# A change to a kernel

A Trainium2 kernel in Tile. Each change is traced through the code before it is run; then its result is given, and at the end why.

## The inputs

From the reference program:

~~~python
D_MODEL = 1024
BATCH = 1
SEQ = 1024
DEPTH = 1
GRID_W = 64
CTX_LEN = 256
LRU_WIDTH = 1280
LRU_BLOCKS = 16
LRU_BLOCK = LRU_WIDTH // LRU_BLOCKS
LRU_CONV = 4
LRU_C = 8.0
RWKV_HEAD = 64
RWKV_WIDTH = 1024
RWKV_HEADS = RWKV_WIDTH // RWKV_HEAD
LORA_W = 64
LORA_A = 64
LORA_G = 160
RWKV_IN = 3 * RWKV_WIDTH + 2 * LORA_W + 2 * LORA_A + LORA_G
N_IN = 2 * LRU_WIDTH + RWKV_IN + 2 * D_MODEL
D_FF = ((8 * D_MODEL // 3 + 255) // 256) * 256
RMS_EPS = 1e-6
GN_EPS = 64e-5
L2_EPS = 1e-12
kernel_name = 'hybrid_rglru_rwkv7_prefix_block'
~~~

The reference program's inputs, by name, type and shape:

~~~text
x: float32 [1, 1024, 1024]
c: float32 [1, 1024]
ctx: float32 [1, 256, 1024]
c_ctx: float32 [1024]
norm_mix_g: float32 [1, 1024]
norm_ffn_g: float32 [1, 1024]
w_mod: float32 [1, 1024, 6144]
b_mod: float32 [1, 6144]
w_in: float32 [1, 1024, 8096]
lru_conv_w: float32 [1, 2, 4, 1280]
lru_conv_b: float32 [1, 2, 1280]
lru_wa: float32 [1, 2, 16, 80, 80]
lru_ba: float32 [1, 2, 1280]
lru_wx: float32 [1, 2, 16, 80, 80]
lru_bx: float32 [1, 2, 1280]
lru_lambda: float32 [1, 2, 1280]
w_o_lru: float32 [1, 1280, 1024]
rwkv_mu: float32 [1, 2, 3488]
rwkv_w0: float32 [1, 2, 1024]
rwkv_w2: float32 [1, 2, 64, 1024]
rwkv_a0: float32 [1, 2, 1024]
rwkv_a2: float32 [1, 2, 64, 1024]
rwkv_g2: float32 [1, 160, 1024]
rwkv_k_k: float32 [1, 1024]
rwkv_k_a: float32 [1, 1024]
rwkv_r_k: float32 [1, 16, 64]
rwkv_ln_g: float32 [1, 1024]
rwkv_ln_b: float32 [1, 1024]
w_o_rwkv: float32 [1, 1024, 1024]
w_out: float32 [1, 1024, 1024]
w_ffn_in: float32 [1, 1024, 5632]
w_ffn_out: float32 [1, 2816, 1024]
norm_final_g: float32 [1024]
~~~

## The kernel

This version passes the check below. Parts that the changes do not touch are left out, as marked.

~~~python
import math
from contextlib import ExitStack
import concourse.bass as bass
import concourse.tile as tile
from concourse import mybir
from concourse._compat import with_exitstack
F32 = mybir.dt.float32
F32R = mybir.dt.float32r
AF = mybir.ActivationFunctionType
ALU = mybir.AluOpType
AX = mybir.AxisListType
PSUM = bass.MemoryType.PSUM
DRAM = bass.MemoryType.DRAM
P = 128
D = 1024
KD = D // P
SEQ = 1024
CTX = 256
T = SEQ + CTX
GRID_W = 64
ROWS = SEQ // GRID_W
LRU = 1280
LBLK = 16
LB = 80
NH = 16
NU = 2 * NH
NSTEP = T // 32
DFF = 2816
KF = DFF // P
LORA_G2 = 32
C0 = math.exp(-0.5)
NEGC0 = -C0
RMS_EPS = 1e-6
GN_EPS = 64e-5
L2_EPS = 1e-12
SEGS = ((0, 512), (512, 512), (1024, 256))
UX0, UY0, R0, K0, V0, WD0, AD0, GD0, GL0, GR0 = 0, 10, 20, 28, 36, 44, 45, 46, 47, 55
NOSYNC = mybir.DependencyInfo(mybir.DependencyClass.NoSync, mybir.DependencyReason.DATA)
class Ctx:
    act_last = None
    def act(self, *a, **b):
        ins = self.nc.scalar.activation(*a, **b).ins
        if self.act_last is not None:
            self.tc.add_manual_dep(ins, self.act_last, NOSYNC, reason="table order")
        self.act_last = ins.name
def bcast(ap, axis, n):
    a = ap.unsqueeze(axis)
    shape = list(a.shape)
    shape[axis] = n
    return a.to_broadcast(shape)
def split(nc, hi, lo, src, eng=None):
    if eng is None:
        nc.scalar.copy(hi, src)
    else:
        eng.tensor_copy(hi, src)
    nc.vector.tensor_tensor(lo, src, hi.bitcast(F32), ALU.subtract)
def load_split(k, src, n, tag):
    nc = k.nc
    raw = k.wpool.tile([P, n], F32, name="wraw_" + tag, tag="wraw", bufs=k.wbufs[0])
    nc.sync.dma_start(raw, src)
    hi = k.wpool.tile([P, n], F32R, name="whi_" + tag, tag="whi", bufs=k.wbufs[1])
    lo = k.wpool.tile([P, n], F32R, name="wlo_" + tag, tag="wlo", bufs=k.wbufs[1])
    split(nc, hi, lo, raw)
    return hi, lo
def mm3(nc, out, wh, wl, xh, xl, first, last):
    nc.tensor.matmul(out, wh, xh, start=first, stop=False)
    nc.tensor.matmul(out, wh, xl, start=False, stop=False)
    nc.tensor.matmul(out, wl, xh, start=False, stop=last)
def rstd_all(k, pool, psum, src, n, tag, bufs=2):
    nc = k.nc
    sq = pool.tile([P, KD, n], F32, name="sq_" + tag, tag="sq", bufs=bufs)
    nc.scalar.activation(sq, src, AF.Square)
    ss = psum.tile([P, 512], F32, name="ss_" + tag, tag="ss", bufs=2)
    for kk in range(KD):
        nc.tensor.matmul(ss[:, 0:n], k.ones, sq[:, kk], start=(kk == 0), stop=(kk == KD - 1))
    rt = pool.tile([P, n], F32, name="rt_" + tag, tag="rt", bufs=2)
    nc.scalar.activation(rt, ss[:, 0:n], AF.Sqrt, bias=k.eps_rms, scale=1.0 / D)
    rs = pool.tile([P, n], F32, name="rs_" + tag, tag="rstd", bufs=5)
    nc.vector.reciprocal(rs, rt)
    return rs
def modulated(k, pool, src, rs, n, gs, sh, hi, lo, tag):
    nc = k.nc
    for kk in range(KD):
        t = pool.tile([P, n], F32, name=f"mt_{tag}_{kk}", tag="mt", bufs=4)
        nc.vector.scalar_tensor_tensor(t, src[:, kk], gs[:, kk:kk + 1], rs, ALU.mult, ALU.mult)
        nc.scalar.activation(hi[:, kk], t, AF.Identity, bias=sh[:, kk:kk + 1])
        nc.vector.scalar_tensor_tensor(lo[:, kk], t, sh[:, kk:kk + 1], hi[:, kk].bitcast(F32), ALU.add, ALU.subtract)
def adaln_pe(k, pool, psum, t, cs):
    nc = k.nc
    wm = pool.tile([P, 2, D], F32, name=f"wm{t}", tag="wm", bufs=2)
    nc.sync.dma_start(wm, k.A["w_mod"][t:t + 2].rearrange("t p f -> p t f"))
    ps = psum.tile([P, 2, 2], F32, name=f"psmod{t}", tag="psmod", bufs=2)
    for i in range(2):
        for kk in range(KD):
            nc.tensor.matmul(ps[:, i], wm[:, i, kk * P:(kk + 1) * P], k.csil[:, kk], start=(kk == 0), stop=(kk == KD - 1))
    nc.vector.tensor_tensor(k.modv[:, t:t + 2], ps, bcast(k.bmod[:, t:t + 2], 2, 2), ALU.add)
def adaln_dve(k, pool, csb, t, cs, n=2):
    nc = k.nc
    wm = pool.tile([P, n, D], F32, name=f"wmt{t}", tag="wmt", bufs=2 if n > 1 else 1)
    nc.sync.dma_start(wm, k.A["w_modT"][t - 8:t - 8 + n].rearrange("t p f -> p t f"))
    for i in range(n):
        for c in cs:
            scr = wm[:, i]
            if c < len(cs) - 1:
                scr = pool.tile([P, D], F32, name=f"scr{t}_{i}_{c}", tag="scr", bufs=1)
            nc.vector.scalar_tensor_tensor(scr, wm[:, i], 1.0, csb[:, c], ALU.mult, ALU.mult, accum_out=k.modv[:, t + i, c:c + 1])
    for c in cs:
        nc.vector.tensor_tensor(k.modv[:, t:t + n, c], k.modv[:, t:t + n, c], k.bmod[:, t:t + n], ALU.add)
def silu_rows(k, pool, n):
    csb = pool.tile([P, n, D], F32, name="csb")
    k.nc.sync.dma_start(csb, bcast(k.A["c_rows"][0:n], 0, P))
    k.nc.scalar.activation(csb, csb, AF.Silu)
    return csb
def small(k, name, shape, pool=None):
    t = (pool or k.cpool).tile(shape, F32, name="c_" + name)
    k.nc.sync.dma_start(t, k.A[name])
    return t
def phase0(k):
    nc, A = k.nc, k.A
    cc = small(k, "c2", [P, KD, 2])
    k.bmod = small(k, "b_mod", [P, 48])
    k.gmix = small(k, "norm_mix_g", [P, KD])
    k.ident = small(k, "ident", [P, P])
    k.gffn = small(k, "norm_ffn_g", [P, KD])
    k.gfin = small(k, "norm_final_g", [P, KD])
    k.ones = k.cpool.tile([P, P], F32, name="ones")
    nc.gpsimd.memset(k.ones, 1.0)
    k.eps_rms = k.cpool.tile([P, 1], F32, name="eps_rms")
    nc.gpsimd.memset(k.eps_rms, RMS_EPS)
    k.csil = k.cpool.tile([P, KD, 2], F32, name="csil")
    nc.scalar.activation(k.csil, cc, AF.Silu)
    k.modv = k.cpool.tile([P, 48, 2], F32, name="modv")
def phase0_h(k):
    nc, A = k.nc, k.A
    with k.tc.tile_pool(name="p0", bufs=1) as pool, k.tc.tile_pool(name="ps0", bufs=1, space=PSUM) as ps:
        csb = silu_rows(k, pool, 2)
        xs, rs = [], []
        for s in range(5):
            xt = pool.tile([P, KD, 256], F32, name=f"xt{s}")
            nc.sync.dma_start(xt, A["ctxT"] if s == 4 else A["xT"][:, :, s * 256:(s + 1) * 256])
            xs.append(xt)
            if s < 4:
                adaln_pe(k, pool, ps, 2 * s, (0, 1))
                adaln_dve(k, pool, csb, 8 + 2 * s, (0, 1))
        for s in range(5):
            rs.append(rstd_all(k, pool, ps, xs[s], 256, f"x{s}", 1))
        gs = k.cpool.tile([P, 2, KD], F32, name="gs_mix")
        sh = k.cpool.tile([P, 2, KD], F32, name="sh_mix")
        for c in range(2):
            nc.vector.scalar_tensor_tensor(gs[:, c], k.modv[:, 8:16, c], 1.0, k.gmix, ALU.add, ALU.mult)
            nc.vector.tensor_copy(sh[:, c], k.modv[:, 0:8, c])
        for s in range(5):
            o, c = s * 256, s // 4
            modulated(k, pool, xs[s], rs[s], 256, gs[:, c], sh[:, c], k.hhi[:, :, o:o + 256], k.hlo[:, :, o:o + 256], f"x{s}")
def inproj(k, m, ps, has_ctx, mt=P, src=None):
    nc = k.nc
    src = k.A["w_in"][m] if src is None else src
    outs = [(ps.tile([P, 512], F32, name=f"pin{m}_{c}", tag="in", bufs=k.inbufs)[0:mt, 0:w], c, w) for c, w in SEGS[0:3 if has_ctx else 2]]
    for f in range(2):
        n = KD // 2 * mt
        raw = k.wpool.tile([P, n], F32, name=f"wraw{m}_{f}", tag="wraw", bufs=2)
        nc.sync.dma_start(raw, src[:, f * n:(f + 1) * n])
        hi = k.wpool.tile([P, n], F32R, name=f"whi{m}_{f}", tag="whi", bufs=2)
        lo = k.wpool.tile([P, n], F32R, name=f"wlo{m}_{f}", tag="wlo", bufs=2)
        split(nc, hi, lo, raw)
        for o, c, w in outs:
            for kk in range(4):
                kg = f * 4 + kk
                mm3(nc, o, hi[:, kk * mt:(kk + 1) * mt], lo[:, kk * mt:(kk + 1) * mt],
                    k.hhi[:, kg, c:c + w], k.hlo[:, kg, c:c + w], kg == 0, kg == KD - 1)
    return outs
def phase_ux(k):
    nc = k.nc
    k.inbufs = 3
    with k.tc.tile_pool(name="pux", bufs=1) as pool, k.tc.tile_pool(name="psux", bufs=2, space=PSUM) as ps, \
            k.tc.tile_pool(name="pl1", bufs=1) as k.lpool1, k.tc.tile_pool(name="plru", bufs=4) as lp:
        lru_consts(k)
        mu_consts(k)
        bg = lru_blocks(k, lp, ps)
        done = 0
        for m in range(10):
            outs = inproj(k, UX0 + m, ps, True)
            u = pool.tile([P, T], F32, name=f"ux{m}", tag="ux")
            ul = u[:, 0:SEQ].rearrange("p (r c) -> p r c", c=GRID_W)
            for q in range(2):
                nc.scalar.copy(ul[:, :, 32 * q:32 * q + 32], outs[q][0].rearrange("p (c r) -> p r c", r=ROWS))
            nc.scalar.copy(u[:, SEQ:T], outs[2][0])
            nc.sync.dma_start(k.ux_d[m * P:(m + 1) * P, :], u)
            while done < 1 + 11 * (m * P // LB - 1):
                prio_next(k, bg, 400)
                done += 1
        fill = plain(k, pool, ps)
        for q in range(NFILL):
            next(fill)
            while done < 11 * 13 + 44 * (q + 1) // NFILL:
                prio_next(k, bg, 400)
                done += 1
            if q % 2 == 1 and q // 2 < KD:
                outs = inproj(k, V0 + q // 2, ps, True)
                with k.tc.high_priority(offset=1500):
                    zv = shift(k, pool, outs, V0 + q // 2 - R0, P, "ux")
                v_rows(k, pool, ps, zv, q // 2)
        for _ in bg:
            pass
NFILL = 16
def plain(k, pool, ps, start=0):
    jobs = [(UY0 + i, k.uy_d, i) for i in range(10)]
    jobs += [(GL0 + i, k.gl_d, i) for i in range(8)] + [(GR0 + i, k.gr_d, i) for i in range(8)]
    for m, dst, i in jobs[start:]:
        for o, c, w in inproj(k, m, ps, False):
            u = pool.tile([P, 512], F32, name=f"ev{m}_{c}", tag="ev", bufs=1)
            k.nc.scalar.copy(u, o)
            k.nc.sync.dma_start(dst[i * P:(i + 1) * P, c:c + w], u)
        yield
def prio_next(k, g, off):
    with k.tc.high_priority(offset=off):
        next(g, None)
def lru_consts(k):
    nc = k.nc
    n = [LB, LBLK, 2]
    k.lcw = small(k, "lru_conv_w", [LB, LBLK, 2, 4], k.lpool1)
    k.lcb = small(k, "lru_conv_b", n, k.lpool1)
    k.lba = small(k, "lru_ba", n, k.lpool1)
    k.lbx = small(k, "lru_bx", n, k.lpool1)
    lam = small(k, "lru_lambda", n, k.lpool1)
    w = [k.lpool1.tile(n, F32, name=f"lt{i}") for i in range(5)]
    ab, e, s, s2, p = w
    nc.scalar.activation(ab, lam, AF.Abs)
    nc.scalar.activation(e, ab, AF.Exp, scale=-1.0)
    nc.vector.tensor_scalar(s, e, 2.0, None, ALU.add)
    nc.vector.reciprocal(s2, s)
    nc.vector.tensor_tensor(s, e, s2, ALU.mult)
    nc.vector.tensor_tensor(s2, s, s, ALU.mult)
    nc.vector.memset(p, 1.0 / 17.0)
    for j in range(7, -1, -1):
        nc.vector.tensor_tensor(p, p, s2, ALU.mult)
        nc.vector.tensor_scalar(p, p, 1.0 / (2 * j + 1), None, ALU.add)
    nc.vector.tensor_tensor(p, p, s, ALU.mult)
    nc.vector.tensor_scalar(ab, lam, -1.0, 0.0, ALU.mult, ALU.max)
    k.cpos = k.lpool1.tile(n, F32, name="cpos")
    nc.vector.scalar_tensor_tensor(k.cpos, p, 2.0, ab, ALU.mult, ALU.add)
    nc.vector.tensor_scalar(k.cpos, k.cpos, 8.0, None, ALU.mult)
    k.cneg = k.lpool1.tile(n, F32, name="cneg")
    nc.vector.tensor_scalar(k.cneg, k.cpos, -1.0, None, ALU.mult)
UPAD = 3 + CTX + 3 + SEQ + 3
UQ = CTX + 3 + SEQ
LGB = (3, 4, 4, 6)
def lru_blocks(k, pool, ps):
    nc = k.nc
    ups = [k.lpool1.tile([LB, UPAD], F32, name=f"upad{i}") for i in range(2)]
    for u in ups:
        nc.gpsimd.memset(u[:, 0:3], 0.0)
        nc.gpsimd.memset(u[:, 3 + CTX:6 + CTX], 0.0)
        nc.gpsimd.memset(u[:, UPAD - 3:UPAD], 0.0)
    def load(n):
        up = ups[n % 2]
        rows = slice(n * LB, (n + 1) * LB)
        nc.sync.dma_start(up[:, 3:3 + CTX], k.ux_d[rows, SEQ:T])
        nc.sync.dma_start(up[:, 6 + CTX:6 + CTX + SEQ], k.ux_d[rows, 0:SEQ])
        gw = pool.tile([LB, 2, 2, LB], F32, name=f"gw{n}", tag="gw", bufs=2)
        nc.sync.dma_start(gw, k.A["lru_w"][n])
        return up, gw
    def conv(n):
        up, gw = load(n)
        out = []
        for d in range(2):
            xc = pool.tile([LB, UQ], F32, name=f"lxc{n}_{d}", tag="lxc", bufs=LGB[3])
            tap = lambda j: up[:, j:j + UQ] if d == 0 else up[:, 6 - j:6 - j + UQ]
            nc.scalar.activation(xc, tap(3), AF.Identity, bias=k.lcb[:, n, d:d + 1], scale=k.lcw[:, n, d, 3:4])
            for j in range(3):
                nc.vector.scalar_tensor_tensor(xc, tap(j), k.lcw[:, n, d, j:j + 1], xc, ALU.mult, ALU.add)
            out.append([xc, gw])
        return out
    k.act_last = None
    act = k.act
    prev = None
    nxt = conv(0)
    yield
    for n in range(LBLK + 1):
        cur, nxt = nxt, None
        if n + 1 < LBLK:
            nxt = conv(n + 1)
            yield
        if n < LBLK:
            gw = cur[0][1]
            sc = lambda v, d: v[:, n, d:d + 1]
            st = lambda nm, d, b: pool.tile([LB, UQ], F32, name=f"{nm}{n}_{d}", tag=nm, bufs=b)
            cur = [[cur[d][0], st("lg0", d, LGB[0]), st("lg1", d, LGB[1]), st("la", d, LGB[2])] for d in range(2)]
            for d in range(2):
                for g in range(2):
                    t = cur[d][1 + g]
                    for o, w in ((0, 1024), (1024, UQ - 1024)):
                        pg = ps.tile([LB, 1024], F32, name=f"pg{n}_{d}_{g}_{o}", tag="pg", bufs=2)
                        for q in range(0, w, 512):
                            e = min(512, w - q)
                            nc.tensor.matmul(pg[:, q:q + e], gw[:, g, d], cur[d][0][:, o + q:o + q + e], start=True, stop=True)
                        act(t[:, o:o + w], pg[:, 0:w], AF.Sigmoid, bias=sc(k.lba if g == 0 else k.lbx, d))
                    yield
            for d in range(2):
                xc, r, gi, a = cur[d]
                act(a, r, AF.Exp, scale=sc(k.cneg, d))
                act(r, r, AF.Tanh, scale=sc(k.cpos, d))
                nc.gpsimd.tensor_tensor(gi, gi, xc, ALU.mult)
                nc.gpsimd.tensor_tensor(xc, a, a, ALU.mult)
                nc.vector.scalar_tensor_tensor(xc, xc, 1.0, r, ALU.add, ALU.mult)
                yield
        if prev is not None:
            for d in range(2):
                act(prev[d][0], prev[d][0], AF.Sqrt)
            yield
            for d in range(2):
                s, _, gi, a = prev[d]
                h = a
                nc.vector.tensor_tensor(s, s, gi, ALU.mult)
                c0, l0 = slice(0, CTX), slice(CTX + 3, UQ)
                if d == 0:
                    nc.vector.tensor_tensor_scan(h[:, c0], a[:, c0], s[:, c0], 0.0, ALU.mult, ALU.add)
                    nc.vector.tensor_tensor_scan(h[:, l0], a[:, l0], s[:, l0], h[:, CTX - 1:CTX], ALU.mult, ALU.add)
                else:
                    rv = lambda v, q: v[:, q][:, ::-1]
                    nc.vector.tensor_tensor_scan(rv(h, c0), rv(a, c0), rv(s, c0), 0.0, ALU.mult, ALU.add)
                    nc.vector.tensor_tensor_scan(rv(h, l0), rv(a, l0), rv(s, l0), h[:, 0:1], ALU.mult, ALU.add)
                yield
            ho = prev[0][0]
            v = lambda h: h[:, CTX + 3:UQ].rearrange("p (r c) -> p r c", c=GRID_W)
            nc.vector.tensor_tensor(ho[:, 0:SEQ].rearrange("p (c r) -> p r c", r=ROWS), v(prev[0][3]), v(prev[1][3]), ALU.add)
            nc.sync.dma_start(k.lru_d[(n - 1) * LB:n * LB, :], ho[:, 0:SEQ])
            yield
        prev = cur
def shift(k, pool, outs, m, mt, tag, bufs=1):
    nc = k.nc
    n = T if len(outs) == 3 else SEQ
    z = pool.tile([mt, n], F32, name=f"z{m}", tag=tag, bufs=bufs)
    mu = k.mu[:, m] if m < 27 else k.mu2
    cm = k.cmu[:, m:m + 1] if m < 27 else k.cmu2
    for p, o, w in outs:
        nc.scalar.activation(z[:, o:o + w], p, AF.Identity, scale=cm[0:mt])
    for p, o, w in outs:
        r = min(w, SEQ - 1) if o == 0 else w - 1
        l = 0 if o == 512 else 1
        for x, y, c in ((slice(o + 1, o + 1 + r), slice(0, r), 0), (slice(o + l - 1, o + w - 1), slice(l, w), 1)):
            nc.vector.scalar_tensor_tensor(z[:, x], p[:, y], mu[0:mt, c:c + 1], z[:, x], ALU.mult, ALU.add)
    return z
def mu_consts(k):
    nc = k.nc
    k.mu = small(k, "mu", [P, 27, 2], k.hpool)
    k.mu2 = small(k, "mu2", [LORA_G2, 2], k.hpool)
    for n, mu, sh in (("cmu", k.mu, [P, 27]), ("cmu2", k.mu2, [LORA_G2, 1])):
        c = k.hpool.tile(sh, F32, name=n)
        flat = mu if len(mu.shape) == 3 else bcast(mu, 1, 1)
        nc.vector.tensor_reduce(c, flat, AX.X, ALU.add)
        nc.vector.tensor_scalar(c, c, -1.0, 1.0, ALU.mult, ALU.add)
        setattr(k, n, c)
def a2_consts(k):
    nc = k.nc
    k.blk2 = small(k, "blk2", [P, 2], k.c2pool)
    k.rkblk = small(k, "rkblk", [P, KD, 2], k.c2pool)
    k.kk_k = small(k, "rwkv_k_k", [P, KD], k.c2pool)
    k.ka = small(k, "rwkv_k_a", [P, KD], k.c2pool)
    k.ka1 = k.c2pool.tile([P, KD], F32, name="ka1")
    nc.vector.tensor_scalar(k.ka1, k.ka, -1.0, 1.0, ALU.mult, ALU.add)
    k.w0 = small(k, "rwkv_w0", [P, 2, KD], k.c2pool)
    k.a0 = small(k, "rwkv_a0", [P, 2, KD], k.c2pool)
def kk_norm(k, pool, ps, zk, j):
    nc = k.nc
    ss = ps.tile([P, 10, 2], F32, name=f"kss{j}", tag="aux")
    for o, n in SEGS:
        sq = pool.tile([P, 512], F32, name=f"ksq{j}_{o}", tag="ksq", bufs=2)
        nc.scalar.activation(sq[:, 0:n], zk[:, o:o + n], AF.Square, scale=k.kk_k[:, j:j + 1])
        for t in range(n // P):
            nc.tensor.matmul(ss[:, o // P + t], sq[:, t * P:(t + 1) * P], k.blk2, start=True, stop=True)
    rt = pool.tile([P, 10, 2], F32, name=f"krt{j}", tag="krt", bufs=1)
    nc.scalar.activation(rt, ss, AF.Sqrt)
    nc.vector.tensor_scalar(rt, rt, L2_EPS, None, ALU.max)
    rr = pool.tile([P, 10, 2], F32, name=f"krr{j}", tag="krr", bufs=1)
    nc.vector.reciprocal(rr, rt)
    kk = pool.tile([P, T], F32, name=f"kk{j}", tag="kk", bufs=2)
    for o, n in SEGS:
        rx = pool.tile([P, 4, 2, 64], F32, name=f"krx{j}_{o}", tag="ksq", bufs=2)
        nc.scalar.copy(rx[:, 0:n // P], bcast(rr[:, o // P:o // P + n // P], 3, 64))
        pb = ps.tile([P, 512], F32, name=f"kpb{j}_{o}", tag="aux")
        for t in range(n // P):
            nc.tensor.transpose(pb[:, t * P:(t + 1) * P], rx[:, t].rearrange("p a b -> p (a b)"), k.ident)
        nc.vector.scalar_tensor_tensor(kk[:, o:o + n], zk[:, o:o + n], k.kk_k[:, j:j + 1], pb[:, 0:n], ALU.mult, ALU.mult)
    return kk
def v_rows(k, pool, ps, zv, j):
    nc = k.nc
    for o, n in SEGS:
        nt = n // P
        vt = pool.tile([P, 4, P], F32, name=f"vt{j}_{o}", tag="vt")
        pv = ps.tile([P, 4, P], F32, name=f"pv{j}_{o}", tag="aux", bufs=1)
        for t in range(nt):
            nc.tensor.transpose(pv[:, t], zv[:, o + t * P:o + (t + 1) * P], k.ident)
        nc.scalar.copy(vt[:, 0:nt], pv[:, 0:nt])
        nc.sync.dma_start(k.v_d.rearrange("(t p) c -> p t c", p=P)[:, o // P:o // P + nt, j * P:(j + 1) * P], vt[:, 0:nt])
def step_of(d, c):
    lat = SEQ // 32
    c = c + 8 if c < lat else c - lat
    return c if d == 0 else (7 - c if c < 8 else 47 - c)
def steps(ap, d, c, n, by=1):
    a = step_of(d, c)
    return ap[a::(by if d == 0 else -by)][0:n]
WSEGS = ((1024, 0), (256, 512), (768,))
def wkv_operands(k, pool, ps, zr, zk, kk, j):
    nc = k.nc
    cs = slice(j * P, (j + 1) * P)
    n = 256
    k.bc = pool.tile([P, 32, 16, 2], F32, name=f"bc{j}", tag="bc", bufs=1)
    def gates(o):
        sl = slice(o, o + n)
        Gs, as_ = [], []
        for d in range(2):
            G = k.gpad[d][k.gturn % 2]
            lo_, hi_ = (0, 64) if d == 0 else (1, 65)
            rs = slice(d * 64, d * 64 + 64)
            pz = ps.tile([P, 2, n], F32, name=f"pz{j}_{o}_{d}", tag="pz", bufs=1)
            nc.tensor.matmul(pz[:, 0], k.w2[rs, cs], k.wdT[rs, sl], start=True, stop=True)
            nc.tensor.matmul(pz[:, 1], k.a2[rs, cs], k.adT[rs, sl], start=True, stop=True)
            k.act(G[:, :, lo_:hi_], pz[:, 0].rearrange("p (a b) -> p a b", b=64), AF.Sigmoid, bias=k.w0[:, d, j:j + 1])
            a = pool.tile([P, n], F32, name=f"av{j}_{o}_{d}", tag="av", bufs=4)
# ... lines 421 to 430 left out
    def operands(o, Gs, as_):
# ... lines 432 to 434 left out
        tl = lambda nm, d, b=4: pool.tile([P, n], F32, name=f"{nm}{j}_{o}_{d}", tag=nm, bufs=b)
        kds, kms = [], []
        for d in range(2):
# ... lines 438 to 441 left out
            em = pool.tile([P, 4, 65], F32, name=f"em{j}_{o}_{d}", tag="em", bufs=4)
# ... lines 443 to 448 left out
            kb = pool.tile([P, 4, 2, 2, 32], F32, name=f"kb{j}_{o}_{d}", tag="kb", bufs=3)
            kr = pool.tile([P, 4, 2, 2, 32], F32, name=f"kr{j}_{o}_{d}", tag="kr", bufs=3)
# ... lines 451 to 465 left out
            km = pool.tile([P, 4, 2, P], F32, name=f"km{j}_{o}_{d}", tag="km", bufs=2)
            pt = ps.tile([P, 4, P], F32, name=f"pkt{j}_{o}_{d}", tag="aux")
# ... lines 468 to 472 left out
        pm = ps.tile([P, 2, 2, 4, 64], F32, name=f"pm{j}_{o}", tag="pm", bufs=1)
        for d, (km, kb, kr) in enumerate(kms):
            for c in range(2):
                for e in range(4):
                    for h in range(2):
                        nc.tensor.matmul(pm[64 * c:64 * c + 64, h, d, e], fl(kb, h, e, c), fl(kr, h, e, c), start=True, stop=True)
            for c in range(2):
                g = slice(64 * d + 32 * c, 64 * d + 32 * c + 32)
# ... lines 481 to 487 left out
        if lat:
            nc.gpsimd.tensor_tensor(kds[0], kds[0], kds[1], ALU.add)
            nc.gpsimd.tensor_tensor(kds[0], kds[0], zr[:, sl], ALU.mult)
            pbn = ps.tile([P, 2, 2], F32, name=f"pbn{j}_{o}", tag="aux")
            for t in range(2):
                nc.tensor.matmul(pbn[:, t], kds[0][:, t * P:(t + 1) * P], k.rkblk[:, j], start=True, stop=True)
            nc.vector.tensor_copy(k.bonus[:, o // P:o // P + 2, j], pbn)
    for grp in WSEGS:
# ... lines 496 to 499 left out
def wkv_inverse(k, pool, bc, j, ctx):
    nc = k.nc
    nm = f"{j}_{int(ctx)}"
    X = pool.tile([P, 32, 32], F32, name="X" + nm, tag="X", bufs=1)
    nc.gpsimd.memset(X, 0.0)
    nc.gpsimd.memset(X.rearrange("p a b -> p (a b)")[:, ::33], 1.0)
    bpt = pool.tile([P, 32, 32], F32, name="bp" + nm, tag="bp", bufs=1)
# ... lines 507 to 509 left out
    for t in range(31):
        m = 31 - t
        tmp = pool.tile([P, 256], F32, name=f"it{nm}_{t}", tag="itmp", bufs=1)
# ... lines 513 to 517 left out
    xo = pool.tile([P, 32, 32], F32, name="xo" + nm, tag="bp", bufs=1)
# ... lines 519 to 532 left out
def phase_a2(k):
    nc = k.nc
    k.inbufs = 3
    with k.tc.tile_pool(name="pa2c", bufs=1) as cp, k.tc.tile_pool(name="pa2", bufs=2) as pool, \
            k.tc.tile_pool(name="psa2", bufs=2, space=PSUM) as ps:
        k.c2pool = cp
        a2_consts(k)
        k.pdec = cp.tile([P, 2, 20, KD], F32, name="pdec")
        k.reset = cp.tile([P, 261], F32, name="reset")
# ... lines 542 to 544 left out
        for d in range(2):
            g = [cp.tile([P, 4, 65], F32, name=f"gpad{d}_{i}") for i in range(2)]
# ... lines 547 to 549 left out
        k.msk = cp.tile([P, 2, 64], F32, name="msk")
        nc.sync.dma_start(k.msk, k.A["wkv_mask"])
        for n in ("w2", "a2"):
            t = cp.tile([P, D], F32, name="l" + n)
            nc.sync.dma_start(t, k.A["rwkv_" + n])
            setattr(k, n, t)
        k.bcc = cp.tile([P, 32, 4, 4, 2], F32, name="bcc")
        z = shift(k, cp, inproj(k, WD0, ps, True), WD0 - R0, P, "wdT")
        k.act(z, z, AF.Tanh)
        k.wdT = z
        k.adT = shift(k, cp, inproj(k, AD0, ps, True), AD0 - R0, P, "adT")
        for m, mt, src, dst in ((GD0, P, None, k.gd_d[0:P]), (28 + R0 - 1, LORA_G2, k.A["w_gd2"], k.gd_d[P:P + LORA_G2])):
            z = shift(k, pool, inproj(k, m, ps, False, mt, src), m - R0, mt, "zr", 2)
            k.act(z, z, AF.Sigmoid)
            nc.sync.dma_start(dst, z)
        fl = lambda b: b.rearrange("p t a b -> p t (a b)")
        invs = []
        def turn(n):
            for _ in range(n):
                while invs and next(invs[0], 0) == 0:
                    invs.pop(0)
        def prepare(j):
            zk = shift(k, pool, inproj(k, K0 + j, ps, True), K0 + j - R0, P, "zk", 2)
            zr = shift(k, pool, inproj(k, R0 + j, ps, False), j, P, "zr", 2)
            return zr, zk, kk_norm(k, pool, ps, zk, j)
        fill = plain(k, pool, ps, NFILL)
        nf, nd = 26 - NFILL, 0
        nxt = prepare(0)
        for j in range(KD):
            cur = nxt
            for i, _ in enumerate(wkv_operands(k, pool, ps, *cur, j)):
                if i == 0 and j + 1 < KD:
                    nxt = prepare(j + 1)
                if i == 0 and j % 4 == 3:
                    invs.append(wkv_inverse(k, pool, k.bcc.rearrange("p t a b c -> p t (a b c)"), j, True))
                turn(2)
                while nd < nf * (5 * j + i + 1) // 38:
# ... lines 587 to 593 left out
def interleave(main, nmain, bg, nbg):
    done = 0
    for i, _ in enumerate(main):
        while done < nbg * (i + 1) // nmain:
            prio_next(k, bg, 400)
            done += 1
    for _ in bg:
        pass
NRING = 3
ORDER = ([8, 9] + list(range(8)), [9, 8] + list(range(7, -1, -1)))
def wkv_setup(k):
    nc, bp = k.nc, k.bp
    z = lambda n, sh: bp.tile(sh, F32, name=n)
# ... lines 607 to 616 left out
def chunk(s, d):
    return ORDER[d][s // 4], (s % 4 if d == 0 else 3 - s % 4)
def pair(ap, i0, i1):
    return ap[i0:i1 + 1:i1 - i0] if i1 > i0 else ap[i0::i1 - i0][0:2]
def chunk_id(s, d):
    b, c = chunk(s, d)
    return 4 * b + c
def new_tvu(k, s):
    nc = k.nc
    ts = []
    src = pair(k.v_d.rearrange("(c s) f -> c s f", s=32), chunk_id(s, 0), chunk_id(s, 1))
    for a in range(2):
        t = k.bpool.tile([P, 2, 8, 64], F32, name=f"tvu{s}_{a}", tag=f"tvu{a}", bufs=2)
        nc.sync.dma_start(t[64:96].rearrange("p d h i -> p d (h i)"), src[:, :, a * 512:a * 512 + 512].rearrange("d s f -> s d f"))
        ts.append(t)
    return ts
def wkv_load(k, s):
    nc = k.nc
    sk = k.skx[s % NRING]
    if s % 4 == 0:
        xc = k.bpool.tile([P, 4, 2, 4, 32], F32, name=f"xc{s}", tag="xc", bufs=2)
        nc.sync.dma_start(xc.rearrange("p n a v t -> p (n a v t)"), k.x_d[:, s:s + 4].rearrange("p s f -> p (s f)"))
        k.xc[s // 4] = xc
    nc.sync.dma_start(sk[0:64, :, 64:P], k.kr_d[s])
    nc.sync.dma_start(sk[64:P].rearrange("p u f -> p (u f)"), k.kbm_d[s].rearrange("r u f -> r (u f)"))
def wkv_chain(k, s):
    nc, pool, ps = k.nc, k.bpool, k.psb
# ... lines 644 to 657 left out
    for a in range(2):
        t = ps.tile([P, 2, 4, 64], F32, name=f"ru{s}_{a}", tag="ru", bufs=2)
        for g in range(4):
            for v in range(4):
                i = (g % 2) * 4 + v
                nc.tensor.matmul(t[32 * g:32 * g + 32, 0, v], sk[0:96, unit(a, g // 2, i), 96:P], tvu[a][0:96, g // 2, i], start=True, stop=True)
        r = pool.tile([P, 4, 64], F32, name=f"rs{s}_{a}", tag="rs", bufs=2)
        nc.scalar.copy(r, t[:, 0])
# ... lines 666 to 668 left out
    for a in range(2):
        for v in range(4):
            nc.tensor.matmul(ru[a][:, 1, v], xb[:, a * 4 + v].rearrange("p a b -> p (a b)"), rs[a][:, v], start=True, stop=True)
        for g in range(4):
            gr = slice(32 * g, 32 * g + 32)
# ... lines 674 to 677 left out
    ys = pool.tile([96, 2, D], F32, name=f"ys{s}", tag="ys", bufs=2) if lat else None
    for a in range(2):
        for d in range(2):
            b, c = chunk(s, d)
            py = ps.tile([P, 8, 64], F32, name=f"py{s}_{a}_{d}", tag="py", bufs=3)
            for i in range(8):
                nc.tensor.matmul(py[m, i], sk[:, unit(a, d, i), m], tvu[a][:, d, i], start=True, stop=True)
            if nxt is not None:
                nt = nxt[a][0:64, d]
# ... lines 687 to 699 left out
def lru_out(k, pool, ps):
    nc, A = k.nc, k.A
    for q in range(2):
        sl = slice(q * 512, q * 512 + 512)
        hs = []
        for i in range(10):
            r = slice(i * P, (i + 1) * P)
            h = pool.tile([P, 512], F32, name=f"lh{q}_{i}", tag="lh", bufs=2)
            u = pool.tile([P, 512], F32, name=f"lu{q}_{i}", tag="lu", bufs=2)
# ... lines 709 to 712 left out
            hi = pool.tile([P, 512], F32R, name=f"lhi{q}_{i}", tag="lhi", bufs=10)
            lo = pool.tile([P, 512], F32R, name=f"llo{q}_{i}", tag="llo", bufs=10)
# ... lines 715 to 717 left out
        for o in range(KD):
            raw = pool.tile([P, 10 * P], F32, name=f"olr{q}_{o}", tag="olr", bufs=1)
            nc.sync.dma_start(raw, A["w_o_lru"][o])
            whi = pool.tile([P, 10 * P], F32R, name=f"olh{q}_{o}", tag="olh", bufs=2)
            wlo = pool.tile([P, 10 * P], F32R, name=f"oll{q}_{o}", tag="oll", bufs=2)
            split(nc, whi, wlo, raw)
            g = pool.tile([P, 512], F32, name=f"olg{q}_{o}", tag="olg", bufs=2)
            nc.sync.dma_start(g, k.gl_d[o * P:(o + 1) * P, sl])
            nc.scalar.activation(g, g, AF.Sigmoid)
            p = ps.tile([P, 512], F32, name=f"pol{q}_{o}", tag="fl", bufs=3)
# ... lines 728 to 730 left out
            t = pool.tile([P, 512], F32, name=f"olt{q}_{o}", tag="olt", bufs=2)
# ... lines 732 to 734 left out
def phase_b(k):
    with k.tc.tile_pool(name="olp", bufs=1) as op, k.tc.tile_pool(name="pso", bufs=1, space=PSUM) as pso, \
            k.tc.tile_pool(name="bp", bufs=1) as k.bp, k.tc.tile_pool(name="bpool", bufs=1) as k.bpool, \
            k.tc.tile_pool(name="psb", bufs=1, space=PSUM) as k.psb:
# ... lines 739 to 753 left out
def group_norm(k, pool, ps, tb):
    nc = k.nc
    tok = slice(tb * P, (tb + 1) * P)
    big = lambda nm: pool.tile([P, NH, 64], F32, name=f"{nm}{tb}", tag=nm)
    sm = lambda nm: pool.tile([P, NH], F32, name=f"{nm}{tb}", tag=nm)
# ... lines 759 to 776 left out
    pg = ps.tile([P, D], F32, name=f"pgate{tb}", tag="pgate", bufs=1)
    for q in range(2):
        c = slice(q * 512, q * 512 + 512)
        nc.tensor.matmul(pg[:, c], k.gd1[:, tok], k.g21[:, c], start=True, stop=False)
        nc.tensor.matmul(pg[:, c], k.gd2[:, tok], k.g22[:, c], start=False, stop=True)
    nc.vector.tensor_tensor(flat(y), flat(y), pg, ALU.mult)
    pt = ps.tile([P, KD, P], F32, name=f"prw{tb}", tag="prw", bufs=1)
# ... lines 784 to 786 left out
def proj(k, ps, name, w, nk, xs):
    nc = k.nc
    p = ps.tile([P, 512], F32, name=name, tag="mm")
    for kk in range(nk):
        c = slice(kk * P, (kk + 1) * P)
        mm3(nc, p, w[0][:, c], w[1][:, c], xs[0](kk), xs[1](kk), kk == 0, kk == nk - 1)
    return p
def phase_c1(k):
    nc, A, tc = k.nc, k.A, k.tc
    with tc.tile_pool(name="pc1", bufs=1) as cp, tc.tile_pool(name="psc1", bufs=3, space=PSUM) as ps:
        t1 = cp.tile([P, KD, SEQ], F32, name="t1")
        k.rwT = k.x1
        with tc.tile_pool(name="pc1a", bufs=2) as gp:
            for n, src, sh in (("gd1", k.gd_d[0:P], [P, SEQ]), ("gd2", k.gd_d[P:P + LORA_G2], [LORA_G2, SEQ]),
                               ("g21", A["rwkv_g2"][0:P], [P, D]), ("g22", A["rwkv_g2"][P:P + LORA_G2], [LORA_G2, D]),
                               ("lng", A["rwkv_ln_g"], [P, D]), ("lnb", A["rwkv_ln_b"], [P, D])):
                t = gp.tile(sh, F32, name="n_" + n, bufs=1)
# ... lines 804 to 808 left out
        with tc.tile_pool(name="pc1b", bufs=1) as bp, tc.tile_pool(name="pc1g", bufs=2) as lp:
            rhi = bp.tile([P, KD, SEQ], F32R, name="rhi")
            rlo = bp.tile([P, KD, SEQ], F32R, name="rlo")
# ... lines 812 to 816 left out
            for o in range(KD):
                w = load_split(k, A["w_o_rwkv"][o], D, f"or{o}")
                g = lp.tile([P, SEQ], F32, name=f"gr{o}", tag="g")
# ... lines 820 to 828 left out
        with tc.tile_pool(name="pc1m", bufs=1) as bp:
            mhi = bp.tile([P, KD, SEQ], F32R, name="mhi")
            mlo = bp.tile([P, KD, SEQ], F32R, name="mlo")
# ... lines 832 to 839 left out
FGROUPS = ((0, 6), (6, 6), (12, 5), (17, 5))
def phase_c2(k):
    nc, A, tc = k.nc, k.A, k.tc
    with tc.tile_pool(name="pc2", bufs=1) as cp:
        hhi = cp.tile([P, KD, SEQ], F32R, name="fhi")
        hlo = cp.tile([P, KD, SEQ], F32R, name="flo")
        gs = cp.tile([P, KD], F32, name="gs_ffn")
        nc.vector.tensor_scalar(gs, k.modv[:, 32:40, 0], 1.0, None, ALU.add)
        nc.vector.tensor_tensor(gs, gs, k.gffn, ALU.mult)
        sh = cp.tile([P, KD], F32, name="sh_ffn")
        nc.vector.tensor_copy(sh, k.modv[:, 24:32, 0])
        with tc.tile_pool(name="pc2n", bufs=2) as pool, tc.tile_pool(name="psc2n", bufs=2, space=PSUM) as ps:
# ... lines 852 to 855 left out
        with tc.tile_pool(name="pc2f", bufs=2) as pool, tc.tile_pool(name="psc2", bufs=2, space=PSUM) as ps:
            for f0, nf in FGROUPS:
                ahi = pool.tile([P, 6, SEQ], F32R, name=f"ahi{f0}", tag="ahi", bufs=1)
                alo = pool.tile([P, 6, SEQ], F32R, name=f"alo{f0}", tag="alo", bufs=1)
                for i in range(nf):
# ... lines 861 to 863 left out
                    for q in range(2):
# ... lines 865 to 868 left out
                        a = pool.tile([P, 512], F32, name=f"sil{f}_{q}", tag="sil")
# ... lines 870 to 878 left out
def phase_out(k):
    nc, tc = k.nc, k.tc
    with tc.tile_pool(name="pout", bufs=2) as pool, tc.tile_pool(name="psout", bufs=2, space=PSUM) as ps:
        for s in range(4):
            sl = slice(s * 256, s * 256 + 256)
            rs = rstd_all(k, pool, ps, k.x1[:, :, sl], 256, f"o{s}")
            xn = pool.tile([P, KD, 256], F32, name=f"xo{s}", tag="xn")
            for kk in range(KD):
                nc.vector.scalar_tensor_tensor(xn[:, kk], k.x1[:, kk, sl], k.gfin[:, kk:kk + 1], rs, ALU.mult, ALU.mult)
            nc.sync.dma_start(k.out.rearrange("(k p) t -> p k t", p=P)[:, :, sl], xn)
def scratch(k):
    d = k.dpool
    t = lambda n, s: d.tile(s, F32, name=n)
# ... lines 892 to 905 left out
def tile_hybrid_block(ctx: ExitStack, tc: tile.TileContext, A, out, stop=None, dump=None):
    k = Ctx()
    k.tc, k.nc, k.A, k.out = tc, tc.nc, A, out
    pool = lambda *a, **b: ctx.enter_context(tc.tile_pool(*a, **b))
# ... lines 910 to 912 left out
    def end(name, **arrs):
        if dump is not None and stop == name:
            for n, a in ((n, arrs[n]) for n in dump):
                k.nc.sync.dma_start(dump[n], a)
        return stop == name
    phase0(k)
    with ExitStack() as ha:
        k.hpool = hp = ha.enter_context(tc.tile_pool(name="hpool", bufs=1))
        k.hhi = hp.tile([P, KD, T], F32R, name="hhi")
        k.hlo = hp.tile([P, KD, T], F32R, name="hlo")
        k.wpool = ha.enter_context(tc.tile_pool(name="wpool", bufs=2))
# ... lines 924 to 926 left out
        phase_ux(k)
        if end("ux", ux=k.ux_d):
            return
        k.bonus = k.cpool.tile([P, 8, 8, 2], F32, name="bonus")
# ... lines 931 to 939 left out
    k.x1 = xp.tile([P, KD, SEQ], F32, name="x1")
    k.eps_gn = k.cpool.tile([P, 1], F32, name="eps_gn")
# ... lines 942 to 947 left out
def unlayout(r):
    import numpy as np
    return np.ascontiguousarray(np.asarray(r).T.reshape(GRID_W, ROWS, D).transpose(1, 0, 2).reshape(1, SEQ, D))
# ... lines 951 to 955 left out
    def ktiles(a):
        return ca(a.reshape(-1, P, a.shape[1]).transpose(1, 0, 2))
    def wtiles(w):
        kin, n = w.shape
        return ca(w.reshape(kin // P, P, n // P, P).transpose(2, 1, 0, 3).reshape(n // P, P, kin))
    def cols(v):
        return ca(v.reshape(-1, P).T)
# ... lines 963 to 1015 left out
_INS = ['x', 'c', 'ctx', 'c_ctx', 'norm_mix_g', 'norm_ffn_g', 'w_mod', 'b_mod', 'w_in', 'lru_conv_w', 'lru_conv_b',
# ... lines 1017 to 1019 left out
def kernel(**inputs):
# ... lines 1021 to 1027 left out
    for name, a in layout({n: inputs[n] for n in _INS}).items():
        a = _np.ascontiguousarray(a)
        arrays[f"in_{name}_dram"] = a
        args[name] = nc.dram_tensor(f"in_{name}_dram", a.shape, _mybir.dt.from_np(a.dtype), kind="ExternalInput").ap()
    out = nc.dram_tensor("out_0_dram", (D, SEQ), F32, kind="ExternalOutput").ap()
    with _tile.TileContext(nc, schedule_with_timeline_sim=True) as tc:
        tile_hybrid_block(tc, args, out)
    r = _run(nc, [arrays], core_ids=[0])
    return unlayout(r.results[0]["out_0_dram"])
~~~

## The check

Each version is built for the chip and then run in the instruction-level simulator with its race detector on. The run must end, and the outputs must be finite and agree with the reference within bounds. A version can fail by a data race, a semaphore race, a deadlock, NaN or inf, wrong values, a read of memory that it has not written, or a refusal by the build. The simulator fills memory that was never written with NaN and refuses most reads of bytes that still belong to an earlier tile. Tile gives a tile its slot at its first write; tiles of one tag take their slots in the order in which the code first writes them, while other ready work may be reordered; a deadlock over slots is found when the kernel is built.

## Change 1, to the kernel above

~~~diff
--- before.py
+++ after.py
@@ -202,7 +202,7 @@
                 v_rows(k, pool, ps, zv, q // 2)
         for _ in bg:
             pass
-NFILL = 16
+NFILL = 14
 def plain(k, pool, ps, start=0):
     jobs = [(UY0 + i, k.uy_d, i) for i in range(10)]
     jobs += [(GL0 + i, k.gl_d, i) for i in range(8)] + [(GR0 + i, k.gr_d, i) for i in range(8)]
~~~

### Trace

1. One hunk: `NFILL = 16` becomes `NFILL = 14`. No tile, tag, shape or engine is edited. The name is used in `for q in range(NFILL)` and `44 * (q + 1) // NFILL` in `phase_ux`, and in `plain(k, pool, ps, NFILL)` and `nf, nd = 26 - NFILL, 0` in `phase_a2`. Buffers reached: `uy_d`, `gl_d`, `gr_d` through `plain`, and `v_d` through `v_rows`.

2. Does every job of `plain` still run once? `jobs` holds 10 + 8 + 8 = 26 entries. In `phase_ux`, 14 calls of `next(fill)` run indices 0 to 13: UY 0..9 and GL 0..3. In `phase_a2` the generator starts at `jobs[14:]`, which is GL 4..7 and GR 0..7, 12 jobs, and `nf` = 26 - 14 = 12. The two constants agree.

3. Does the second loop reach 12? The bound is `nf * (5 * j + i + 1) // 38`. At j=0, i=0 it is 12*1//38 = 0. At j=3, i=2 it is 12*18//38 = 5. At j=7, i=2 it is 12*38//38 = 12. If i goes to 4, 12*40//38 is still 12. The loop body is left out, but the count reaches 12 and does not exceed it, so the `plain` work is complete by the printed bound.

4. Does the background LRU generator still get its calls? At q=0 the target is 143 + 44//14 = 146; at q=6 it is 143 + 22 = 165; at q=13 it is 143 + 44 = 187. Before the change the last target was also 187. Whatever remains is drained by `for _ in bg: pass`. `prio_next` uses `next(g, None)`, so exhaustion is harmless. The LRU work is only paced differently.

5. The same loop carries a third job: `if q % 2 == 1 and q // 2 < KD:` guards `inproj(k, V0 + q // 2, ...)`, `shift`, and `v_rows(k, pool, ps, zv, q // 2)`. With KD = 8, do all eight V blocks get a trip? By hand: q=1 gives block 0, q=3 gives 1, q=7 gives 3, q=13 gives 6. Block 7 needs q=15, and the range now ends at 13. At 16 the last trip was q=15, so eight blocks were produced; now there are seven.

6. What does block 7 write? `v_rows` stores to `k.v_d.rearrange("(t p) c -> p t c", p=P)[:, ..., j * P:(j + 1) * P]`. For j=7 these are columns 896..1023, on all token rows: the three `SEGS` cover 4 + 4 + 2 groups of 128, which is 1280 rows. The other calls fill columns 0..895 only.

7. Does other code fill columns 896..1023? `prepare(j)` in `phase_a2` projects `K0 + j` and `R0 + j` only; `plain` writes only uy, gl and gr. No other printed line calls `v_rows` or uses `V0`. Parts of `phase_a2`, `scratch` and `tile_hybrid_block` are left out, so a writer there cannot be seen; the printed lines show none.

8. Are those columns read? `new_tvu` takes `src[:, :, a * 512:a * 512 + 512]` and DMAs it into `t[64:96]` as `(h i)`. For a=1 this covers columns 512..1023, so h=6 and h=7 (512 + 384 = 896 onward) receive the missing bytes. The tile itself has earlier writes in columns 0..895, so it has a place in DRAM, and this part of it has no writer.

9. Are the values used or masked? In `wkv_chain`, `i = (g % 2) * 4 + v` gives i = 6 and 7 for g = 1 or 3 with v = 2, 3, and the matmul contracts `tvu[a][0:96, g // 2, i]`, rows 64..95 included. The result goes through `nc.scalar.copy(r, t[:, 0])` into the next matmul. Any zero in `sk` would not remove a NaN. The consumption is therefore real.

10. Does the smaller amount of work alter space or slots? The tags `ux`, `vt`, `in` and `ev` keep their sizes and `bufs`; fewer tiles pass through them in `phase_ux`, and two more through `plain` in `phase_a2`. No new slot cycle arises from the printed lines.

11. Weighing: the plain jobs and LRU pacing close by their counts. The loop bound also served as the V-block count, and block 7 of `v_d` is lost on every schedule. The first a=1 load in `new_tvu` reads never-written DRAM, which the simulator has filled with NaN. The forecast is a read of unwritten memory; NaN in the WKV chain is its consequence and the nearest alternative name.

Verdict before the run: it reads memory that it has not written, or goes out of bounds (chance of passing: 3 in 100).

### Result

The version produced NaN or inf.

~~~text
NonfiniteError: v_d_66 has 8192 nan elements, 25%
~~~

## Trying a fix

Steps 5 to 9 found this fault. One a=1 load from `v_d` has 2 * 32 * 512 = 32768 elements; block 7 supplies 64 * 128 = 8192, the message's 25%. The repair must write that block while `NFILL` stays 14; a tail loop does so.

~~~diff
--- before.py
+++ after.py
@@ -201,4 +201,9 @@
                     zv = shift(k, pool, outs, V0 + q // 2 - R0, P, "ux")
                 v_rows(k, pool, ps, zv, q // 2)
+        for j in range(NFILL // 2, KD):
+            outs = inproj(k, V0 + j, ps, True)
+            with k.tc.high_priority(offset=1500):
+                zv = shift(k, pool, outs, V0 + j - R0, P, "ux")
+            v_rows(k, pool, ps, zv, j)
         for _ in bg:
             pass
~~~

The main loop writes blocks 0 to 6, and `range(NFILL // 2, KD)` adds exactly block 7, so all 1024 columns of `v_d` have a writer. The tail uses the same tags, sizes and pools, so no space is added. Remaining risk lies in the two `plain` jobs moved into `phase_a2`, whose loop is partly left out, and in a changed schedule exposing a slot cycle. Both seem small, since the counts close at 12. Chance of passing: 92 in 100.

The patched version passed the check.

The run confirms that the simulator accepts `NFILL = 14` with the tail loop, which cures the fault by computing and storing the missing block; the patched version was not run on a chip. Block 7 now follows block 6 directly; at `NFILL = 16` two `plain` jobs stood between them. The try states the a=1 load as fact, though the message names no access, so that part is likely. No other printed place needs mending.

## Why change 1 failed

The deciding rule, that the simulator fills memory that was never written with NaN, comes from the check's description. At `NFILL = 16` the trip q = 15 protected these columns, because it supplied the last V block. With the tail loop, `NFILL // 2` starts where the odd trips stop. A chip would be harmed by the failing version too, since by the code it would use whatever `v_d` held there (not run).

The trace in hindsight. Step 5 decided it, and steps 6 and 8 carried it to the load that the message's share supports.

Step 10 is false in "two more through `plain` in `phase_a2`", said of tiles: two more jobs pass, each with two `in` and two `ev` tiles, so four of each.

Step 11 put NaN in the WKV chain as a consequence; the message names `v_d` itself.

The two results make a hidden writer of block 7 unlikely, the doubt step 7 left open over unprinted lines. Steps 3 and 9 also touch partly unprinted code; the patched version's pass bears out the count in step 3.

To carry over. When a loop's trip count is lowered, list every job its index drives, including those under a condition such as `q % 2 == 1`, and check that the last needed index is still reached. Here the `plain` jobs were rebalanced by `26 - NFILL`, but the V blocks were not.
